# A change to a kernel

A Trainium2 kernel in raw Bass. Each change is traced through the code before it is run; then its result is given, and at the end why.

## The inputs

From the reference program:

~~~python
D_MODEL = 1024
BATCH = 1
SEQ = 512
DEPTH = 1
DEC_BATCH = 1
DEC_SEQ = 1024
PAST_LEN = 128
GRID_W = 64
N_ATTN_HEADS = 8
HEAD_DIM = 64
ATTN_WIDTH = N_ATTN_HEADS * HEAD_DIM
WIN_ROWS_MAX = 8
WIN_COLS = 16
CONV_WIDTH = D_MODEL - ATTN_WIDTH
CONV_GROUPS = 8
CONV_K = 31
IN_COLS = 3 * ATTN_WIDTH + 2 * CONV_WIDTH
N_EXPERTS = 16
EC_FACTOR = 2
D_EXPERT = 2816
N_MOD = 6
EPS = 1e-6
kernel_name = "hymba_na_conformer_ec_encoder"
_drawn_inputs = setup_inputs
def setup_inputs(seed: int = 0) -> dict:
    key = jax.random.key(seed)
    ks = jax.random.split(key, 24)
    f32 = jnp.float32
    nrm = lambda k, shape, s: (jax.random.normal(k, shape, f32) * s).astype(f32)
    return {
        "x_prompt": nrm(ks[0], (BATCH, SEQ, D_MODEL), 1.0),
        "x_sample": nrm(ks[1], (DEC_BATCH, DEC_SEQ, D_MODEL), 1.0),
        "c_prompt": nrm(ks[2], (BATCH, D_MODEL), 1.0),
        "c_sample": nrm(ks[3], (DEC_BATCH, D_MODEL), 1.0),
        "ada_w": nrm(ks[4], (D_MODEL, N_MOD * D_MODEL), 0.5 * D_MODEL ** -0.5),
        "ada_b": nrm(ks[5], (N_MOD * D_MODEL,), 0.01),
        "norm1_g": 1.0 + nrm(ks[6], (D_MODEL,), 0.01),
        "w_in": nrm(ks[7], (D_MODEL, IN_COLS), D_MODEL ** -0.5),
        "q_norm_g": 1.0 + nrm(ks[8], (HEAD_DIM,), 0.01),
        "k_norm_g": 1.0 + nrm(ks[9], (HEAD_DIM,), 0.01),
        "rpb": nrm(ks[10], (N_ATTN_HEADS, 2 * WIN_ROWS_MAX - 1, 2 * WIN_COLS - 1), 0.1),
        "conv_w": nrm(ks[11], (CONV_K, CONV_WIDTH), CONV_K ** -0.5),
        "conv_b": nrm(ks[12], (CONV_WIDTH,), 0.01),
        "conv_ln_g": 1.0 + nrm(ks[13], (CONV_WIDTH,), 0.01),
        "conv_ln_b": nrm(ks[14], (CONV_WIDTH,), 0.01),
        "w_out": nrm(ks[15], (D_MODEL, D_MODEL), D_MODEL ** -0.5),
        "norm2_g": 1.0 + nrm(ks[16], (D_MODEL,), 0.01),
        "w_router": nrm(ks[17], (D_MODEL, N_EXPERTS), D_MODEL ** -0.5),
        "w_gate": nrm(ks[18], (N_EXPERTS, D_MODEL, D_EXPERT), D_MODEL ** -0.5),
        "w_up": nrm(ks[19], (N_EXPERTS, D_MODEL, D_EXPERT), D_MODEL ** -0.5),
        "w_down": nrm(ks[20], (N_EXPERTS, D_EXPERT, D_MODEL), D_EXPERT ** -0.5),
    }
def setup_inputs(seed=0):
    import zlib
    import numpy as np
    out = dict(_drawn_inputs(seed))
    spreads = {}
    factors = {'ada_b': 6.957,
     'norm1_g': 8.0,
     'q_norm_g': 8.0,
     'k_norm_g': 8.0,
     'rpb': 8.0,
     'conv_b': 8.0,
     'conv_ln_g': 8.0,
     'conv_ln_b': 29.766,
     'norm2_g': 8.0}
    for name, (base, spread) in spreads.items():
        noise = np.random.default_rng([zlib.crc32(name.encode()), seed]).standard_normal(out[name].shape)
        drawn = base * np.exp(spread * noise) if base else spread * noise
        out[name] = jnp.asarray(drawn.astype(out[name].dtype))
    for name, factor in factors.items():
        out[name] = (out[name] * factor).astype(out[name].dtype)
    return out
~~~

## The kernel

This version passes the check below. Parts that the changes do not touch are left out, as marked.

~~~python
from contextlib import ExitStack
import numpy as np
import concourse.bass as bass
from concourse import mybir
F32 = mybir.dt.float32
F32R = mybir.dt.float32r
U32 = mybir.dt.uint32
ALU = mybir.AluOpType
ACT = mybir.ActivationFunctionType
AX = mybir.AxisListType
P = 128
D = 1024
KD = D // P
PROMPT, SAMPLE = 512, 1024
TOKENS = PROMPT + SAMPLE
TILES = TOKENS // P
NCH = TOKENS // 512
MODS = 6
HEADS, DH = 8, 64
WA = HEADS * DH
WC = D - WA
IN_COLS = 3 * WA + 2 * WC
GRID_W, WIN_ROWS, WIN_COLS = 64, 8, 16
CONV_K = 31
PAD = CONV_K // 2
EXPERTS, FACTOR, FF = 16, 2, 2816
EPS = 1e-6
CAP_P = FACTOR * PROMPT // EXPERTS
CAP_S = FACTOR * SAMPLE // EXPERTS
CAP = CAP_P + CAP_S
# ... lines 31 to 33 left out
Q_COLS, K_COLS = 16, 32
COL_BLOCKS = GRID_W // Q_COLS
KEY_COL0 = [min(max(Q_COLS * j - WIN_COLS // 2, 0), GRID_W - K_COLS) for j in range(COL_BLOCKS)]
ROW_SETS = [(0, 0, 0, 8, 8, 0), (PROMPT, 0, 0, 12, 16, 256), (PROMPT, 8, 4, 12, 16, 640)]
PATTERN = [0, 1, 1, 2]
BIAS_COLS = 1024
EARLY_GAP = 13216
BELOW_V, BELOW_QK, BELOW_BIAS_P = 6656, 5632, 4096
# ... lines 42 to 51 stand in the diff
    return 0 if group(tile) == 0 else 1 + (tile * P - PROMPT) // (SAMPLE // 2)
def program(nc, A, outs):
    g = ExitStack()
    sems = {}
    def sem(name):
        if name not in sems:
            sems[name] = g.enter_context(nc.semaphore(name))
        return sems[name]
    def dram(name, shape):
        return nc.dram_tensor(name, shape, F32, kind="Internal").ap()
    ada_d = dram("ada_d", [2, MODS * D])
    qk_d = dram("qk_d", [8, P, TOKENS])
    conv_d = dram("conv_d", [4, P, TOKENS])
    v_d = dram("v_d", [TOKENS, WA])
    xhat_d = dram("xhat_d", [TOKENS, D])
    y_d = [outs[0].rearrange("b l d -> (b l) d"), outs[1].rearrange("b l d -> (b l) d")]
    x_d = [A["x_prompt"].rearrange("b l d -> (b l) d"), A["x_sample"].rearrange("b l d -> (b l) d")]
    def rows_of(pair, t):
        r = t * P if group(t) == 0 else t * P - PROMPT
        return pair[group(t)][r:r + P, :]
    def sb(ctx, name, shape, dt=F32):
        return ctx.enter_context(nc.sbuf_tensor(name, shape, dt))
    def ps(ctx, name, shape):
        return ctx.enter_context(nc.psum_tensor(name, shape, F32))
    with g:
        ident = sb(g, "ident", [P, P])
# ... lines 78 to 82 left out
        modv = sb(g, "modv", [P, 2, 4, KD])
        a1 = sb(g, "a1", [P, 2, KD])
        a2 = sb(g, "a2", [P, 2, KD])
# ... lines 86 to 94 left out
        store_counts = front(nc, A, sem, sb, ps, ada_d, rows_of, x_d, qk_d, conv_d, v_d,
              ident, ones64, eps_col, vecs, convp, qkg, modv, a1, a2, bias_p, bias_s, qk0, v)
        affT = sb(g, "affT", [80, SAMPLE // 2])
        o_ctx = ExitStack()
        with o_ctx:
            attn = sb(o_ctx, "attn", [P, 4, TOKENS])
            with ExitStack() as beside:
                wo = sb(beside, "wo_split", [P, KD, 2, D], F32R)
                sb(beside, "below_conv3", [P, CONV_GAP])
                conv = sb(beside, "conv3", [P, NCH, 4, 512])
# ... lines 105 to 120 stand in the diff
MOD_TURN = {0: 1, 1: 2, 3: 3, 4: 4}
MOD_COUNT = {0: 2, 1: 4, 3: 6, 4: 8}
Z_COL0 = {"q": 0, "k": WA, "v": 2 * WA, "value": 3 * WA, "gate": 3 * WA + WC}
# ... lines 124 to 126 left out
CONV_DONE = [2 + (CONV_K * (j + 1) - 1) // TAPS_STEP for j in range(4)]
# ... lines 128 to 138 left out
def in_parts(jobs, s):
    late = [job for job in jobs[s] if job[0] == "mean" and CONV_DONE[job[1]] == s]
# ... lines 141 to 147 left out
def front(nc, A, sem, sb, ps, ada_d, rows_of, x_d, qk_d, conv_d, v_d,
          ident, ones64, eps_col, vecs, convp, qkg, modv, a1, a2, bias_p, bias_s, qk0, v):
    XR, WR, AR = 3, 3, 3
# ... lines 151 to 160 left out
    x_loaded = [sem(f"x_loaded{i}") for i in range(XR)]
# ... lines 162 to 191 left out
    with ExitStack() as c:
# ... lines 193 to 196 left out
        w_raw = sb(c, "w_raw", [P, WR, KD, P])
# ... lines 198 to 220 left out
        xt = view(AR * 4 * D, XR, D)
# ... lines 222 to 224 left out
        at = 6 * TOKENS
# ... lines 226 to 229 left out
        A_P, A_S = 0, PROMPT + 2 * PAD
# ... lines 231 to 241 left out
        def load_w(sp, ct):
# ... lines 243 to 245 left out
            col = Z_COL0[kind] + j * P
# ... lines 247 to 260 left out
        def conv_cols(n):
            at = A_P if n == 0 else A_S + (n - 1) * 512
# ... lines 263 to 265 left out
        with nc.Block() as block:
# ... lines 267 to 270 left out
            def _(sp):
# ... lines 272 to 318 left out
                for s in range(NZ + 3):
# ... lines 320 to 332 left out
                    while n < len(stores) and stores[n][0] == s:
                        _, what, i = stores[n]
# ... lines 335 to 367 left out
            def _(pe):
# ... lines 369 to 498 left out
            def _(act):
# ... lines 500 to 527 left out
                for k in range(KD):
                    for grp, cols in ((0, slice(0, PROMPT)), (1, slice(PROMPT, TOKENS))):
                        m = act.activation(h_hi[:, k, cols], xhT[:, k, cols], ACT.Identity,
                                           bias=modv[:, grp, 0, k:k + 1], scale=a1[:, grp, k:k + 1])
# ... lines 532 to 558 left out
                for s in range(NZ + 3):
# ... lines 560 to 593 left out
                    for j in range(4):
                        if s == LN_STEP[j] + 1:
                            act.wait_ge(ln_norm, NCH * (j + 1))
                            act.activation(acc[j % 2], acc[j % 2], ACT.Silu, bias=convp[:, j, CONV_K + 2:CONV_K + 3],
                                           scale=convp[:, j, CONV_K + 1:CONV_K + 2]).then_inc(ln_out, 1)
# ... lines 599 to 601 left out
            def _(pool):
# ... lines 603 to 622 left out
            def _(dve):
# ... lines 624 to 668 left out
                for s in range(1, NZ + 3):
# ... lines 670 to 698 left out
                    for job in jobs[s]:
# ... lines 700 to 704 left out
                        elif kind == "ss":
# ... lines 706 to 710 left out
                            dve.tensor_tensor(out, out, r, ALU.mult).then_inc(qk_out, 1)
                    if s < NZ:
                        kind, j = Z_TILES[s]
                        if kind == "value":
                            dve.wait_ge(z_done, s + 1)
                            dve.wait_ge(z_act, sum(acts[:s + 1]))
# ... lines 717 to 722 left out
                            dve.tensor_tensor(u[j % 2][:, U_S + PAD:U_S + PAD + SAMPLE], p1, sg[:, PROMPT:TOKENS],
                                              ALU.mult).then_inc(z_dve, 1)
    return [16 * sum(parts(stores[n]) for n in range(i, len(stores), 3)) for i in range(3)]
def conv_chunk(conv_d, n):
    return conv_d.rearrange("j p t -> p j t")[:, :, n * 512:(n + 1) * 512]
def load_v(sp, v, v_d, j, n0, n1, half, loaded):
    v_rows = v_d.rearrange("(n r c) d -> r c n d", r=4, c=GRID_W)
    cols = slice(half * (WA // 2), (half + 1) * (WA // 2))
    for r in range(4):
        sp.dma_start(v[r * K_COLS:(r + 1) * K_COLS, :, :].rearrange("p (n j) d -> p n j d", j=COL_BLOCKS)[:, n0:n1, j, cols],
                     v_rows[r, KEY_COL0[j]:KEY_COL0[j] + K_COLS, n0:n1, cols]).then_inc(loaded, 16)
def attend(nc, A, sem, sb, ps, store_counts, qk_d, v_d, ada_d, conv_d, ident, attn, bias_p, bias_s, qk0, v, conv, wo, mh, ml, gate1, wr, w_raw):
    NB = len(BLOCKS)
    UNITS = HEADS * NB
    PAIRS = UNITS // 2
# ... lines 738 to 740 left out
    bias_first = sem("bias_first_loaded")
    stored = [sem(f"z_stored{i}") for i in range(3)]
    bias_loaded = [sem(f"bias_loaded{i}") for i in range(4)]
# ... lines 744 to 753 stand in the diff
        qk = (qk0, qk1)
        sc = sb(c, "sc", [P, 2, 384])
# ... lines 756 to 762 left out
        bias = sb(c, "bias", [P, 4, 3, BIAS_COLS])
        psS = ps(c, "psSc", [P, 4, 512])
        psT = ps(c, "psPT", [P, 2, 512])
# ... lines 766 to 770 left out
        def bias_of(h, s, j):
            at, w = ROW_SETS[s][5], ROW_SETS[s][3] * K_COLS
# ... lines 773 to 778 left out
        with nc.Block() as block:
            @block.sync
            def _(sp):
                def heads(t, cols, loaded):
                    if t >= 2:
                        sp.wait_ge(s_done, 2 * NB * (t - 1))
                    for w in range(2):
                        sp.dma_start(qk[t % 2][:, w, cols], qk_d[4 * w + t][:, cols]).then_inc(loaded, 16)
                def biases(h):
                    if h >= 6:
                        sp.wait_ge(s_biased, 2 * NB * 2)
                    sp.dma_start(bias[:, (h - 2) % 4], A["bias"][h]).then_inc(bias_loaded[(h - 2) % 4], 16)
                for j in range(1, COL_BLOCKS):
                    load_v(sp, v, v_d, j, 0, 2, 0, v_loaded[j // 2])
                for j in range(COL_BLOCKS):
# ... lines 794 to 796 left out
                heads(1, slice(0, TOKENS), qk_loaded[1])
                biases(2)
                biases(3)
                sp.wait_ge(s_done, 2 * NB)
                for j in range(COL_BLOCKS):
                    load_v(sp, v, v_d, j, 0, 6, 1, v_loaded[3])
                for t in (2, 3):
                    heads(t, slice(0, TOKENS), qk_loaded[t])
# ... lines 805 to 811 stand in the diff
                    sp.dma_start(gate1[:, grp, :], ada_d[grp:grp + 1, 2 * D:3 * D].to_broadcast([P, D])).then_inc(gate_loaded, 16)
                sp.dma_start(wr[:, :, :], A["w_router"].rearrange("(k p) n -> p k n", k=KD)).then_inc(wr_loaded, 16)
            @block.tensor
            def _(pe):
                def scores(i):
                    h, b, s, j = unit(i)
                    t0, qr, kr, rows, _, _ = ROW_SETS[s]
# ... lines 819 to 823 left out
                    at = t0 + qr * GRID_W + j * P
# ... lines 825 to 835 left out
                def pv(u):
                    h, b, s, j = unit(2 * u)
                    t0, qr, kr, rows, _, _ = ROW_SETS[s]
# ... lines 839 to 842 left out
                    elif u == COL_BLOCKS:
                        pe.wait_ge(v_loaded[2], 16 * 4 * COL_BLOCKS)
# ... lines 845 to 864 left out
            def _(dve):
                for u in range(PAIRS + 4):
# ... lines 867 to 881 left out
                    if 1 <= u < PAIRS + 1:
# ... lines 883 to 887 left out
                        for i in (e, e + 1):
                            dve.tensor_scalar(pr[:, i % PR, 0:w], pr[:, i % PR, 0:w], rs[:, i % 4:i % 4 + 1], None,
                                              ALU.mult).then_inc(p_scaled, 1)
                    if u >= 4:
# ... lines 892 to 895 left out
                        out = attn[:, h // 2, t0 + qr * GRID_W:t0 + (qr + 8) * GRID_W].rearrange(
                            "p (r c) -> p r c", c=GRID_W)[:, :, j * Q_COLS:(j + 1) * Q_COLS]
# ... lines 898 to 906 stand in the diff
                        dve.wait_ge(w_hi_ready, k + 1)
                        dve.tensor_tensor(wo[:, k, 1, :], w_raw[:, k, :], wo[:, k, 0, :].bitcast(F32),
                                          ALU.subtract).then_inc(w_lo_ready, 1)
            @block.scalar
            def _(act):
                def w_hi(k):
                    act.wait_ge(w_loaded[k], 16)
                    act.activation(wo[:, k, 0, :], w_raw[:, k, :], ACT.Copy).then_inc(w_hi_ready, 1)
# ... lines 915 to 924 stand in the diff
                    if u < PAIRS:
                        w = ROW_SETS[unit(2 * u)[2]][3] * K_COLS
                        for i in (2 * u, 2 * u + 1):
# ... lines 928 to 932 left out
                            act.activation(pr[:, i % PR, 0:w], sc[:, i % 2, 0:w], ACT.Exp, bias=nm[:, i % 4:i % 4 + 1], scale=-1.0,
                                           accum_out=sm[:, i % 4:i % 4 + 1]).then_inc(p_ready, 1)
                    if u >= 2:
# ... lines 936 to 938 left out
                        if o >= 2:
                            act.wait_ge(o_done, o - 1)
# ... lines 941 to 950 stand in the diff
    m_hi, m_lo, mixed = sem("mix_hi"), sem("mix_lo"), sem("mixed")
    x_loaded = [sem(f"x3_loaded{i}") for i in range(XR)]
    gated, x1_ready, sq_done, ms_done, rt_done, r_done, xh_ready = (
        sem("gated"), sem("x1_ready"), sem("x1_sq"), sem("x1_ms"), sem("x1_rt"), sem("x1_rstd"), sem("xh_ready"))
    x1_stored = [sem(f"x1_stored{i}") for i in range(XR)]
    xh_stored = [sem(f"xh_stored{i}") for i in range(2)]
    xhT_done, h2_ready, logit_done, l_max, l_neg, l_exp, l_rec, aff_ready, aff_t, aff_out, wr_loaded, aff_zero = (
        sem("xhT_done"), sem("h2_ready"), sem("logit_done"), sem("l_max"), sem("l_neg"), sem("l_exp"), sem("l_rec"),
        sem("aff_ready"), sem("aff_turned"), sem("aff_out"), sem("w_router_loaded"), sem("aff_zero"))
# ... lines 960 to 966 stand in the diff
        af = small[:, 256:256 + 160].rearrange("p (a t) -> p a t", t=80)
        psO = ps(c, "psMix", [P, 4, 512])
        psT = ps(c, "psXT", [P, 2, 512])
        psL = ps(c, "psLog", [P, 2, 512])
        with nc.Block() as block:
# ... lines 972 to 978 stand in the diff
                            load_conv(n)
                    if s < TILES:
# ... lines 981 to 993 stand in the diff
                    sp.wait_ge(xh_stored[i], 16 * (TILES // 2))
            @block.gpsimd
            def _(pool):
                pool.memset(af[:, :, :], 0.0).then_inc(aff_zero, 1)
                pool.memset(affT[:, :], -1.0).then_inc(aff_zero, 1)
            @block.tensor
            def _(pe):
                def mix_part(s, n, ks):
                    for k in ks:
                        if s == 0 and n == 0:
                            pe.wait_ge(w_lo_ready, k + 1)
                        for i, (m, w) in enumerate(((mh, w_hi), (mh, w_lo), (ml, w_hi))):
# ... lines 1006 to 1023 left out
                def turn_affinities(t):
                    pe.wait_ge(aff_ready, t + 1)
                    if t >= 1:
                        pe.wait_ge(aff_out, t)
                    pe.transpose(psL[0:80, 1, 0:P], af[:, t % 2, :], ident[:, :]).then_inc(aff_t, 1)
# ... lines 1029 to 1033 left out
                pe.wait_ge(wr_loaded, 16)
                for s in range(1, TILES + 2):
                    if s < TILES:
                        pe.wait_ge(m_lo, s + 1)
                        if s >= 2:
                            pe.wait_ge(gated, s - 1)
# ... lines 1040 to 1042 left out
                    if s < TILES:
                        mix_part(s, 1, range(KD // 2))
                    if 1 <= s < TILES + 1:
                        turn(s - 1)
                    if s < TILES:
# ... lines 1048 to 1051 left out
            def _(act):
                def split(t):
                    if t >= 2:
# ... lines 1055 to 1061 stand in the diff
                    act.activation(w_hi[:, k, :], w_raw[:, k, :], ACT.Copy).then_inc(w_hi_ready, 1)
                for s in range(TILES + 2):
                    if 1 <= s < TILES + 1:
                        t = s - 1
                        act.wait_ge(x1_ready, t + 1)
                        act.activation(tg, xt[:, t % XR, :], ACT.Square,
# ... lines 1068 to 1070 left out
                    if s + 1 < TILES:
                        split(s + 1)
                    if s >= 2:
# ... lines 1074 to 1077 left out
                        act.activation(ex[:, t % 2, :], psL[:, 0, 0:EXPERTS], ACT.Exp, bias=lg[:, 1, t % 2:t % 2 + 1],
                                       accum_out=lg[:, 2, t % 2:t % 2 + 1]).then_inc(l_exp, 1)
                    if 1 <= s < TILES + 1:
                        t = s - 1
                        act.wait_ge(xhT_done, t + 1)
                        if t >= 2:
# ... lines 1084 to 1096 stand in the diff
                for k in range(2, KD):
                    dve.wait_ge(w_hi_ready, k + 1)
                    dve.tensor_tensor(w_lo[:, k, :], w_raw[:, k, :], w_hi[:, k, :].bitcast(F32),
                                      ALU.subtract).then_inc(w_lo_ready, 1)
                dve.wait_ge(gate_loaded, 32)
                dve.wait_ge(aff_zero, 2)
                def logits_front(t):
                    dve.wait_ge(logit_done, t + 1)
                    dve.reduce_max(lg[:, 0, t % 2:t % 2 + 1], psL[:, 0, 0:EXPERTS], AX.X).then_inc(l_max, 1)
                    dve.wait_ge(l_max, t + 1)
                    dve.tensor_scalar(lg[:, 1, t % 2:t % 2 + 1], lg[:, 0, t % 2:t % 2 + 1], -1.0, None, ALU.mult).then_inc(l_neg, 1)
                def logits_back(t):
# ... lines 1109 to 1123 stand in the diff
                        dve.wait_ge(mixed, t + 1)
                        dve.wait_ge(x_loaded[t % XR], 16 * (t // XR + 1))
# ... lines 1126 to 1132 stand in the diff
                        keep_affinities(s - 3)
                    if s == TILES:
                        logits_front(s - 2)
                    if 1 <= s < TILES + 1:
                        t = s - 1
                        dve.wait_ge(sq_done, t + 1)
                        dve.tensor_scalar(st[:, 1, t:t + 1], st[:, 0, t:t + 1], 1.0 / D, EPS, ALU.mult, ALU.add).then_inc(ms_done, 1)
                        dve.wait_ge(rt_done, t + 1)
                        dve.reciprocal(st[:, 3, t:t + 1], st[:, 2, t:t + 1]).then_inc(r_done, 1)
                        dve.wait_ge(r_done, t + 1)
                        if t >= 2:
# ... lines 1144 to 1159 stand in the diff
    flipped, merged = sem("second_half_flipped"), sem("halves_merged")
    gate_loaded = sem("gate2_loaded")
    gu_loaded = [sem(f"w_gu_loaded{i}") for i in range(RING_GU)]
# ... lines 1163 to 1170 left out
    xp_rest = sem("xg_p_rest_zeroed")
# ... lines 1172 to 1177 left out
    with ExitStack() as c:
# ... lines 1179 to 1190 left out
        sl = sb(c, "sl", [P, 2, CAP])
        hid = sb(c, "hid", [P, 2, CAP])
        hs = sb(c, "hs", [P, HS, 2 * CAP], F32R)
# ... lines 1194 to 1201 stand in the diff
        keep = sb(c, "keep", [P, 3, EXPERTS])
        gsel = sb(c, "gsel", [P, 48])
        isel = sb(c, "isel", [P, 48], U32)
        iall = sb(c, "iall", [P, EXPERTS], U32)
        gnow = sb(c, "gnow", [P, 2])
        inow = sb(c, "inow", [P, 2, 4], U32)
        psG = ps(c, "psG", [P, 4, 512])
        psY = ps(c, "psY", [P, 4, 512])
        def e_at(ap, e):
            return ap[bass.ds(e, 1)]
        w_gu = A["w_gu"]
        w_dn = A["w_down"].rearrange("e (c t p) d -> e c p t d", c=CHUNKS, t=2)
        with nc.Block() as block:
            @block.sync
            def _(sp):
                sp.dma_start(flip[:, :], A["flip"]).then_inc(gate_loaded, 16)
                for grp in range(2):
                    sp.dma_start(gate2[:, grp, :], ada_d[grp:grp + 1, 5 * D:6 * D].to_broadcast([P, D])).then_inc(gate_loaded, 16)
# ... lines 1220 to 1240 left out
                loads(0, True)
                with sp.Fori(1, EXPERTS) as e:
                    loads(e, False)
# ... lines 1244 to 1252 stand in the diff
                def turn(k, bank):
                    pe.transpose(psG[:, bank, 2 * CAP:2 * CAP + P], xg_s[:, k * P:(k + 1) * P], ident[:, :])
# ... lines 1255 to 1261 stand in the diff
                pe.wait_ge(g_loaded_s, 16)
                for k in range(KD):
                    mm = pe.transpose(psG[:, k // 4, (k % 4) * P:(k % 4 + 1) * P], xg_s[:, k * P:(k + 1) * P], ident[:, :])
# ... lines 1265 to 1318 left out
            def _(pool):
# ... lines 1320 to 1324 left out
                def lists(e, slot):
                    pool.tensor_copy(inow[:, slot, 0:1], isel[:, bass.ds(e, 1)])
                    pool.tensor_copy(inow[:, slot, 2:3], isel[:, bass.ds(e, 1)])
                    pool.tensor_copy(inow[:, slot, 3:4], isel[:, bass.ds(e + 32, 1)])
                    pool.tensor_copy(inow[:, slot, 1:2], iall[:, bass.ds(e, 1)]).then_inc(idx_now, 1)
                def scatter(e):
                    pool.wait_ge(y_scaled, 3 * e + 3)
                    pool.sem_inc(pool_steps)
                    pool.indirect_dma_start(out=y_d[1], out_offset=bass.IndirectOffsetOnAxis(ap=inow[:, 0, 3:4], axis=0),
                                            in_=ye[:, :], in_offset=None, compute_op=ALU.add).then_inc(y_sent_s, 16)
                    pool.indirect_dma_start(out=y_d[0], out_offset=bass.IndirectOffsetOnAxis(ap=inow[0:CAP_P, 0, 2:3], axis=0),
# ... lines 1336 to 1343 stand in the diff
                    pool.wait_ge(g_loaded_s, 16 * (e + 1))
                    pool.wait_ge(g_loaded_p, 16 * (e + 1))
# ... lines 1346 to 1353 left out
                    if not last:
                        gather(inow[0:CAP_P, 1, 0:1], inow[:, 1, 1:2])
# ... lines 1356 to 1364 left out
            def _(act):
                def stage(k, bank):
                    for grp, b, cols in ((1, bank, slice(0, P)), (0, bank + 1, slice(P, CAP))):
                        m = act.activation(xst[:, k, cols], psG[:, b, 2 * CAP:2 * CAP + cols.stop - cols.start], ACT.Identity,
                                           bias=modv[:, grp, 2, k:k + 1], scale=a2[:, grp, k:k + 1])
                    m.then_inc(xs_ready, 1)
                def hi(e, i, m):
# ... lines 1372 to 1376 left out
                    act.activation(w_hi[:, i % 2, m], raw_gu[:, s, m, i % 2], ACT.Copy).then_inc(gu_hi, 1)
# ... lines 1378 to 1394 left out
                def step(e, i, first, last):
# ... lines 1396 to 1416 left out
                    act.activation(hs[:, i % HS, 0:CAP], hid[:, a, :], ACT.Copy).then_inc(hid_hi, 1)
# ... lines 1418 to 1430 left out
                for k in range(KD):
                    if k % 4 == 0:
                        act.wait_ge(x_turned, k + 4)
                    act.activation(xst[:, k, 0:P], psG[:, k // 4, (k % 4) * P:(k % 4 + 1) * P], ACT.Identity,
                                   bias=modv[:, 1, 2, k:k + 1], scale=a2[:, 1, k:k + 1]).then_inc(xs_ready, 1)
                act.wait_ge(merged, 6)
                xsplit(0)
                for e in range(EXPERTS):
                    expert(e, e == 0, e == EXPERTS - 1)
# ... lines 1440 to 1460 stand in the diff
                dve.tensor_tensor(gsel[:, 32:48], first[:, 0, :], second[:, 0, :], ALU.max)
                dve.tensor_scalar(keep[:, 1, :], second[:, 1, :], float(SAMPLE // 2), None, ALU.add).then_inc(merged, 1)
                dve.wait_ge(merged, 2)
                dve.tensor_tensor(keep[:, 2, :], first[:, 1, :], keep[:, 1, :], ALU.subtract).then_inc(merged, 1)
                dve.wait_ge(merged, 3)
                dve.tensor_tensor(keep[:, 2, :], keep[:, 2, :], keep[:, 0, :], ALU.mult).then_inc(merged, 1)
# ... lines 1467 to 1469 left out
                dve.tensor_scalar(iall[:, :], keep[:, 1, :], float(PROMPT), None, ALU.add)
                dve.tensor_copy(isel[:, 32:48], keep[:, 1, :]).then_inc(sel_ready, 1)
                def lo(e, i, m):
                    dve.wait_ge(gu_hi, 2 * (e * FT + i) + m + 1)
                    dve.tensor_tensor(w_lo[:, i % 2, m], raw_gu[:, (i // 2) % RING_GU, m, i % 2],
                                      w_hi[:, i % 2, m].bitcast(F32), ALU.subtract).then_inc(gu_lo, 1)
                def lo_down(e, i):
                    dve.wait_ge(dn_hi, e * FT + i + 1)
                    dve.tensor_tensor(d_lo[:, i % DS], raw_dn[:, (i // 2) % RING_DN, i % 2],
                                      d_hi[:, i % DS].bitcast(F32), ALU.subtract).then_inc(dn_lo, 1)
                def xsplit(e):
                    dve.wait_ge(x_hi, e + 1)
                    dve.tensor_tensor(xe[:, :, 1, :], xst[:, :, :], xe[:, :, 0, :].bitcast(F32), ALU.subtract).then_inc(x_lo, 1)
                def y_out(e):
                    dve.wait_ge(pool_steps, 2 * e + 1)
                    dve.tensor_copy(gnow[:, 0:1], gsel[:, bass.ds(e, 1)])
                    dve.tensor_copy(gnow[:, 1:2], gsel[:, bass.ds(e + 32, 1)]).then_inc(y_scaled, 1)
# ... lines 1487 to 1491 left out
                    dve.tensor_tensor(yp[:, :], psY[0:CAP_P, 2:4, :].rearrange("p a b -> p (a b)"), yp[:, :], ALU.add).then_inc(y_scaled, 1)
# ... lines 1493 to 1545 left out
    for t0, qr0, kr0, rows, grid_rows, at in ROW_SETS:
# ... lines 1547 to 1576 left out
def kernel(**inputs):
# ... lines 1578 to 1584 left out
    outs = [nc.dram_tensor(f"out_{i}", s, mybir.dt.from_np(np.dtype(d)), kind="ExternalOutput").ap()
# ... lines 1586 to 1589 left out
~~~

## The check

Each version is built for the chip and then run in the instruction-level simulator with its race detector on. The run must end, and the outputs must be finite and agree with the reference within bounds. A version can fail by a data race, a semaphore race, a deadlock, NaN or inf, wrong values, a read of memory that it has not written, or a refusal by the build. The simulator fills memory that was never written with NaN and refuses most reads of bytes that still belong to an earlier tile. The race detector takes semaphore waits and drains, with what follows from them, as order. Queue order serves between TensorE's matmuls and transposes, except in the row-tile case below; on another engine it does not order a compute instruction's write after an earlier compute instruction's read, whatever the distance. It also counts as data races, when nothing orders them, two engines on one PSUM bank and 32-partition quadrant, reads included; two matmuls from different row tiles of one tiling mode into one bank and quadrant; and two Pool instructions in which different Q7 cores both read or both write the same 16 partitions, the cores being counted from each operand's start partition. A wait on an engine's compute instruction covers its earlier compute instructions. Most reads of SBUF or PSUM bytes last written under another tensor's name are refused, padding included.

## Change 1, to the kernel above

~~~diff
--- before.py
+++ after.py
@@ -42,10 +42,16 @@
 QK_GAP, ATTEND_GAP = 232, 3328
 CONV_GAP = 1536
 X3_GAP = 512
-ML_GAP = 3072
+ML_GAP = 512
 SMALL = 832
+BELOW_VALS = 50624
 BLOCKS = [(s, j) for s in range(3) for j in range(COL_BLOCKS)]
 V_ROWS = [(0, 0), (0, 4), (PROMPT, 0), (PROMPT, 4), (PROMPT, 8), (PROMPT, 12)]
+MIX_ORDER = list(range(PROMPT // P, TILES)) + list(range(PROMPT // P))
+CHUNK_ORDER = [MIX_ORDER[4 * n] // 4 for n in range(TILES // 4)]
+ROUNDS = CAP_S // 8
+ROUNDS_AT = {TILES - 2: (1, 1), TILES - 1: (1, 2), TILES: (0, 3)}
+EARLY_ROUNDS = sum(a + b for a, b in ROUNDS_AT.values())
 def group(tile):
     return 0 if tile * P < PROMPT else 1
 def routed_set(tile):
@@ -105,16 +111,22 @@
                 mh = sb(beside, "mh", [P, 2, KD, P], F32R)
                 sb(beside, "below_x3", [P, X3_GAP])
                 xt = sb(beside, "x3", [P, 3, D])
+                h2 = sb(beside, "h2", [P, 2, KD, P])
+                affP = sb(beside, "affP", [EXPERTS, PROMPT])
                 sb(beside, "below_ml", [P, ML_GAP])
                 ml = sb(beside, "ml", [P, 2, KD, P], F32R)
                 gate1 = sb(beside, "gate1", [P, 2, D])
                 wr = sb(beside, "wr", [P, KD, EXPERTS])
                 small = sb(beside, "mix_small", [P, SMALL])
                 w_raw = sb(beside, "wo_raw", [P, KD, D])
+            with ExitStack() as late:
+                sb(late, "below_vals", [P, BELOW_VALS - 6656])
+                vals = sb(late, "vals", [80, CAP_S])
+                idxu = sb(late, "idxu", [80, CAP_S], U32)
             attend(nc, A, sem, sb, ps, store_counts, qk_d, v_d, ada_d, conv_d, ident, attn, bias_p, bias_s, qk0, v, conv, wo, mh, ml, gate1, wr, w_raw)
             mix(nc, A, sem, sb, ps, rows_of, x_d, y_d, conv_d, xhat_d, ident, eps_col, modv, a2, affT, attn,
-                conv, wo, mh, ml, gate1, wr, w_raw, xt, small)
-        experts(nc, A, sem, sb, ps, y_d, ada_d, xhat_d, ident, modv, a2, affT)
+                conv, wo, mh, ml, gate1, wr, w_raw, xt, h2, small, affP, vals, idxu)
+        experts(nc, A, sem, sb, ps, y_d, ada_d, xhat_d, ident, modv, a2, affT, vals, idxu)
 Z_TILES = [("gate", 0), ("value", 0), ("gate", 1), ("value", 1), ("q", 0), ("k", 0), ("v", 0),
            ("gate", 2), ("value", 2), ("q", 1), ("k", 1), ("gate", 3), ("value", 3), ("v", 1), ("q", 2), ("k", 2),
            ("v", 2), ("q", 3), ("k", 3), ("v", 3)]
@@ -744,10 +756,10 @@
     s_done, s_biased, p_ready, p_scaled = (
         sem("s_done"), sem("s_biased"), sem("p_ready"), sem("p_scaled"))
     pT_done, pT_out, o_done, r_ready, o_out = sem("pT_done"), sem("pT_out"), sem("o_done"), sem("r_ready"), sem("o_out")
-    conv_loaded, gate_loaded, wr_loaded = sem("conv_loaded0"), sem("gate1_loaded"), sem("w_router_loaded")
+    conv_loaded, gate_loaded, wr_loaded = sem(f"conv_loaded{CHUNK_ORDER[0]}"), sem("gate1_loaded"), sem("w_router_loaded")
     w_loaded = [sem(f"w_out_loaded{i}") for i in range(KD)]
     w_hi_ready, w_lo_ready, m_hi, m_lo = sem("w_out_hi"), sem("w_out_lo"), sem("mix_hi"), sem("mix_lo")
-    PROMPT_OUT = PAIRS - NB + COL_BLOCKS
+    FIRST = slice(MIX_ORDER[0] * P, (MIX_ORDER[0] + 1) * P)
     with ExitStack() as c:
         sb(c, "beside_v", [P, len(V_ROWS) * COL_BLOCKS * WA])
         qk1 = sb(c, "qk1", [P, 2, TOKENS])
@@ -805,7 +817,7 @@
                     biases(2 * t)
                     biases(2 * t + 1)
                 sp.wait_ge(s_biased, 2 * NB * 3)
-                sp.dma_start(conv[:, 0, :, :], conv_chunk(conv_d, 0)).then_inc(conv_loaded, 16)
+                sp.dma_start(conv[:, 0, :, :], conv_chunk(conv_d, CHUNK_ORDER[0])).then_inc(conv_loaded, 16)
                 for k in range(KD):
                     sp.dma_start(w_raw[:, k, :], A["w_out"][k * P:(k + 1) * P, :]).then_inc(w_loaded[k], 16)
                 for grp in range(2):
@@ -898,9 +910,10 @@
                         dve.tensor_copy(out, psO[:, o % 2, 0:P].rearrange("p (r c) -> p r c", c=Q_COLS)).then_inc(o_out, 1)
                     if u == PAIRS - 2:
                         dve.wait_ge(m_hi, 1)
-                        dve.tensor_tensor(ml[:, 0, 0:4], attn[:, :, 0:P], mh[:, 0, 0:4].bitcast(F32), ALU.subtract)
-                    if u == PAIRS - 1:
-                        dve.tensor_tensor(ml[:, 0, 4:8], conv[:, 0, :, 0:P], mh[:, 0, 4:8].bitcast(F32),
+                        dve.tensor_tensor(ml[:, 0, 4:8], conv[:, 0, :, 0:P], mh[:, 0, 4:8].bitcast(F32), ALU.subtract)
+                    if u == PAIRS:
+                        dve.wait_ge(m_hi, 2)
+                        dve.tensor_tensor(ml[:, 0, 0:4], attn[:, :, FIRST], mh[:, 0, 0:4].bitcast(F32),
                                           ALU.subtract).then_inc(m_lo, 1)
                     if u in (PAIRS, PAIRS + 1):
                         k = u - PAIRS
@@ -915,10 +928,10 @@
                 for u in range(PAIRS + 2):
                     if u == PAIRS - 3:
                         act.wait_ge(conv_loaded, 16)
-                        act.activation(mh[:, 0, 4:8], conv[:, 0, :, 0:P], ACT.Copy)
-                    if u == PAIRS - 2:
-                        act.wait_ge(o_out, PROMPT_OUT)
-                        act.activation(mh[:, 0, 0:4], attn[:, :, 0:P], ACT.Copy).then_inc(m_hi, 1)
+                        act.activation(mh[:, 0, 4:8], conv[:, 0, :, 0:P], ACT.Copy).then_inc(m_hi, 1)
+                    if u == PAIRS:
+                        act.wait_ge(o_out, PAIRS - COL_BLOCKS)
+                        act.activation(mh[:, 0, 0:4], attn[:, :, FIRST], ACT.Copy).then_inc(m_hi, 1)
                     if u >= PAIRS:
                         act.wait_ge(o_done, PAIRS - COL_BLOCKS)
                         w_hi(u - PAIRS)
@@ -941,10 +954,20 @@
                         act.activation(pT[:, o % 2, 0:n, :, :].rearrange("p m w q -> p w m q"),
                                        psT[:, :, 0:n * P].rearrange("p w (m q) -> p w m q", q=P), ACT.Copy).then_inc(pT_out, 1)
                 w_hi(2)
+def top_round(dve, vals, idxu, affT, r, top_v, top_i, top_d):
+    sl8 = slice(8 * r, 8 * r + 8)
+    if r:
+        dve.wait_ge(top_d, r)
+    dve.max(vals[:, sl8], affT[:, :]).then_inc(top_v, 1)
+    dve.wait_ge(top_v, r + 1)
+    dve.max_index(idxu[:, sl8], vals[:, sl8], affT[:, :]).then_inc(top_i, 1)
+    dve.wait_ge(top_i, r + 1)
+    dve.match_replace(affT[:, :], vals[:, sl8], affT[:, :], -2.0).then_inc(top_d, 1)
 def mix(nc, A, sem, sb, ps, rows_of, x_d, y_d, conv_d, xhat_d, ident, eps_col, modv, a2, affT, attn,
-        conv, wo, mh, ml, gate1, wr, w_raw, xt, small):
+        conv, wo, mh, ml, gate1, wr, w_raw, xt, h2, small, affP, vals, idxu):
     XR = 3
-    conv_loaded = [sem(f"conv_loaded{i}") for i in range(NCH)]
+    top_v, top_i, top_d = sem("top_vals"), sem("top_idx"), sem("top_drop")
+    conv_loaded = [sem(f"conv_loaded{i}") for i in CHUNK_ORDER]
     gate_loaded = sem("gate1_loaded")
     w_loaded = [sem(f"w_out_loaded{i}") for i in range(KD)]
     w_hi_ready, w_lo_ready = sem("w_out_hi"), sem("w_out_lo")
@@ -960,7 +983,6 @@
     with ExitStack() as c:
         w_hi, w_lo = wo[:, :, 0, :], wo[:, :, 1, :]
         tg, xh = w_raw[:, XR, :], w_raw[:, XR + 1:XR + 3, :]
-        h2 = w_raw[:, XR + 3:XR + 5, :].rearrange("p a (k t) -> p a k t", k=KD)
         st = small[:, 0:4 * TILES].rearrange("p (a t) -> p a t", t=TILES)
         lg = small[:, 64:72].rearrange("p (a t) -> p a t", t=2)
         ex = small[:, 128:128 + 2 * EXPERTS].rearrange("p (a t) -> p a t", t=EXPERTS)
@@ -972,7 +994,7 @@
             @block.sync
             def _(sp):
                 def load_conv(n):
-                    sp.dma_start(conv[:, n, :, :], conv_chunk(conv_d, n)).then_inc(conv_loaded[n], 16)
+                    sp.dma_start(conv[:, n, :, :], conv_chunk(conv_d, CHUNK_ORDER[n])).then_inc(conv_loaded[n], 16)
                 for s in range(TILES + 2):
                     if s == 1:
                         for n in range(1, NCH):
@@ -981,13 +1003,13 @@
                         if s >= XR:
                             sp.wait_ge(x1_stored[s % XR], 16 * (s // XR))
                             sp.wait_ge(xh_ready, s - XR + 1)
-                        sp.dma_start(xt[:, s % XR, :], rows_of(x_d, s)).then_inc(x_loaded[s % XR], 16)
+                        sp.dma_start(xt[:, s % XR, :], rows_of(x_d, MIX_ORDER[s])).then_inc(x_loaded[s % XR], 16)
                     if s >= 2:
                         t = s - 2
                         sp.wait_ge(x1_ready, t + 1)
-                        sp.dma_start(rows_of(y_d, t), xt[:, t % XR, :]).then_inc(x1_stored[t % XR], 16)
+                        sp.dma_start(rows_of(y_d, MIX_ORDER[t]), xt[:, t % XR, :]).then_inc(x1_stored[t % XR], 16)
                         sp.wait_ge(xh_ready, t + 1)
-                        sp.dma_start(xhat_d[t * P:(t + 1) * P, :], xh[:, t % 2, :]).then_inc(xh_stored[t % 2], 16)
+                        sp.dma_start(xhat_d[MIX_ORDER[t] * P:(MIX_ORDER[t] + 1) * P, :], xh[:, t % 2, :]).then_inc(xh_stored[t % 2], 16)
                 for i in range(XR):
                     sp.wait_ge(x1_stored[i], 16 * (TILES // XR))
                 for i in range(2):
@@ -1055,7 +1077,8 @@
                         act.wait_ge(mixed, t - 1)
                     if t % 4 == 0:
                         act.wait_ge(conv_loaded[t // 4], 16)
-                    act.activation(mh[:, t % 2, 0:4], attn[:, :, t * P:(t + 1) * P], ACT.Copy)
+                    at = MIX_ORDER[t] * P
+                    act.activation(mh[:, t % 2, 0:4], attn[:, :, at:at + P], ACT.Copy)
                     act.activation(mh[:, t % 2, 4:8], conv[:, t // 4, :, t % 4 * P:(t % 4 + 1) * P], ACT.Copy).then_inc(m_hi, 1)
                 for k in range(3, KD):
                     act.wait_ge(w_loaded[k], 16)
@@ -1084,13 +1107,15 @@
                             act.wait_ge(logit_done, t - 1)
                         for k in range(KD):
                             m = act.activation(h2[:, t % 2, k, :], psT[:, k // 4, (k % 4) * P:(k % 4 + 1) * P], ACT.Identity,
-                                               bias=modv[:, group(t), 2, k:k + 1], scale=a2[:, group(t), k:k + 1])
+                                               bias=modv[:, group(MIX_ORDER[t]), 2, k:k + 1],
+                                               scale=a2[:, group(MIX_ORDER[t]), k:k + 1])
                         m.then_inc(h2_ready, 1)
             @block.vector
             def _(dve):
                 def split(t):
-                    dve.wait_ge(m_hi, t + 1)
-                    dve.tensor_tensor(ml[:, t % 2, 0:4], attn[:, :, t * P:(t + 1) * P], mh[:, t % 2, 0:4].bitcast(F32),
+                    at = MIX_ORDER[t] * P
+                    dve.wait_ge(m_hi, t + 2)
+                    dve.tensor_tensor(ml[:, t % 2, 0:4], attn[:, :, at:at + P], mh[:, t % 2, 0:4].bitcast(F32),
                                       ALU.subtract)
                     dve.tensor_tensor(ml[:, t % 2, 4:8], conv[:, t // 4, :, t % 4 * P:(t % 4 + 1) * P], mh[:, t % 2, 4:8].bitcast(F32),
                                       ALU.subtract).then_inc(m_lo, 1)
@@ -1109,15 +1134,23 @@
                     dve.wait_ge(l_exp, t + 1)
                     dve.reciprocal(lg[:, 3, t % 2:t % 2 + 1], lg[:, 2, t % 2:t % 2 + 1]).then_inc(l_rec, 1)
                     dve.wait_ge(l_rec, t + 1)
-                    at = 32 * routed_set(t)
+                    at = 32 * routed_set(MIX_ORDER[t])
                     if t >= 2:
                         dve.wait_ge(aff_t, t - 1)
                     dve.tensor_scalar(af[:, t % 2, at:at + EXPERTS], ex[:, t % 2, :], lg[:, 3, t % 2:t % 2 + 1], None,
                                       ALU.mult).then_inc(aff_ready, 1)
                 def keep_affinities(t):
-                    at, col = 32 * routed_set(t), (t % 4) * P
+                    at, cols = 32 * routed_set(MIX_ORDER[t]), slice((t % 4) * P, (t % 4 + 1) * P)
                     dve.wait_ge(aff_t, t + 1)
-                    dve.tensor_copy(affT[at:at + EXPERTS, col:col + P], psL[at:at + EXPERTS, 1, 0:P]).then_inc(aff_out, 1)
+                    out = affT[at:at + EXPERTS, cols] if at else affP[:, cols]
+                    dve.tensor_copy(out, psL[at:at + EXPERTS, 1, 0:P]).then_inc(aff_out, 1)
+                taken = [0]
+                def rounds(s, place):
+                    for _ in range(ROUNDS_AT.get(s, (0, 0))[place]):
+                        if taken[0] == 0:
+                            dve.wait_ge(aff_out, SAMPLE // P)
+                        top_round(dve, vals, idxu, affT, taken[0], top_v, top_i, top_d)
+                        taken[0] += 1
                 for s in range(TILES + 3):
                     if 1 <= s < TILES + 1:
                         t = s - 1
@@ -1126,7 +1159,7 @@
                         if t >= 1:
                             dve.wait_ge(sq_done, t)
                         dve.tensor_tensor(tg, psO[:, 2 * (t % 2):2 * (t % 2) + 2, :].rearrange("p a b -> p (a b)"),
-                                          gate1[:, group(t), :], ALU.mult).then_inc(gated, 1)
+                                          gate1[:, group(MIX_ORDER[t]), :], ALU.mult).then_inc(gated, 1)
                         dve.wait_ge(gated, t + 1)
                         dve.tensor_tensor(xt[:, t % XR, :], xt[:, t % XR, :], tg, ALU.add).then_inc(x1_ready, 1)
                     if s >= 3:
@@ -1144,16 +1177,20 @@
                             dve.wait_ge(xhT_done, t - 1)
                             dve.wait_ge(xh_stored[t % 2], 16 * (t // 2))
                         dve.tensor_scalar(xh[:, t % 2, :], xt[:, t % XR, :], st[:, 3, t:t + 1], None, ALU.mult).then_inc(xh_ready, 1)
+                        rounds(s, 0)
                     if s + 1 < TILES:
                         split(s + 1)
                     if 2 <= s < TILES + 2:
                         if s != TILES:
                             logits_front(s - 2)
                         logits_back(s - 2)
-def experts(nc, A, sem, sb, ps, y_d, ada_d, xhat_d, ident, modv, a2, affT):
+                        rounds(s, 1)
+                dve.wait_ge(aff_out, TILES)
+                dve.wait_ge(top_d, EARLY_ROUNDS)
+                dve.tensor_copy(affT[0:EXPERTS, :], affP[:, :])
+def experts(nc, A, sem, sb, ps, y_d, ada_d, xhat_d, ident, modv, a2, affT, vals, idxu):
     RING_GU, RING_DN = 3, 3
     HS, DS = 4, 3
-    ROUNDS = CAP_S // 8
     AHEAD, BEHIND = 2, 2
     top_v, top_i, top_d = sem("top_vals"), sem("top_idx"), sem("top_drop")
     idx_f, tT_done, sel_ready = sem("idx_float"), sem("top_turned"), sem("sel_ready")
@@ -1194,8 +1231,6 @@
         ye = sb(c, "ye", [P, D])
         yp = sb(c, "yp", [CAP_P, D])
         gate2 = sb(c, "gate2", [P, 2, D])
-        vals = sb(c, "vals", [80, CAP_S])
-        idxu = sb(c, "idxu", [80, CAP_S], U32)
         idxf = sb(c, "idxf", [80, CAP_S])
         flip = sb(c, "flip", [P, P])
         top = sb(c, "top", [P, 2, 80])
@@ -1244,9 +1279,13 @@
             @block.tensor
             def _(pe):
                 pe.wait_ge(top_v, ROUNDS)
-                pe.transpose(psG[:, 0, 0:80], vals[:, :], ident[0:80, 0:80]).then_inc(tT_done, 1)
+                own = slice(CAP_S - CAP_P, CAP_S)
+                pe.transpose(psG[:, 0, 0:80], vals[:, :], ident[0:80, 0:80])
+                pe.transpose(psG[0:CAP_P, 3, 0:EXPERTS], vals[0:EXPERTS, own], ident[0:EXPERTS, 0:EXPERTS]).then_inc(tT_done, 1)
                 pe.wait_ge(idx_f, 1)
-                pe.transpose(psG[:, 1, 0:80], idxf[:, :], ident[0:80, 0:80]).then_inc(tT_done, 1)
+                pe.transpose(psG[:, 1, 0:80], idxf[:, :], ident[0:80, 0:80])
+                pe.transpose(psG[0:CAP_P, 3, EXPERTS:2 * EXPERTS], idxf[0:EXPERTS, own],
+                             ident[0:EXPERTS, 0:EXPERTS]).then_inc(tT_done, 1)
                 pe.wait_ge(gate_loaded, 48)
                 pe.wait_ge(merged, 1)
                 pe.matmul(psG[:, 2, 0:2 * EXPERTS], flip[:, :], top[:, :, 64:80], start=True, stop=True).then_inc(flipped, 1)
@@ -1255,7 +1294,7 @@
                     pe.transpose(psG[:, bank + 1, 2 * CAP:2 * CAP + P], xg_p[:, k * P:(k + 1) * P],
                                  ident[:, :]).then_inc(x_turned, 1)
                 pe.wait_ge(sel_ready, 1)
-                pe.wait_ge(xp_rest, 1)
+                pe.wait_ge(xp_rest, 3)
                 pe.wait_ge(g_loaded_p, 16)
                 for k in range(KD):
                     pe.transpose(psG[:, 2 + k // 4, (k % 4) * P:(k % 4 + 1) * P], xg_p[:, k * P:(k + 1) * P], ident[:, :])
@@ -1336,8 +1375,12 @@
                                             in_=yp[:, :], in_offset=None, compute_op=ALU.add).then_inc(y_sent_p, 16)
                     pool.wait_ge(y_sent_s, 16 * (e + 1))
                     pool.wait_ge(y_sent_p, 16 * (e + 1))
+                pool.memset(gsel[:, :], 0.0).then_inc(xp_rest, 1)
+                pool.wait_ge(xp_rest, 1)
+                pool.memset(isel[:, :], 0).then_inc(xp_rest, 1)
+                pool.wait_ge(xp_rest, 2)
                 pool.memset(xg_p[CAP_P:P, :], 0.0).then_inc(xp_rest, 1)
-                pool.wait_ge(xp_rest, 1)
+                pool.wait_ge(xp_rest, 3)
                 pool.wait_ge(sel_ready, 1)
                 gather(isel[0:CAP_P, 0:1], iall[:, 0:1])
                 def expert(e, last):
@@ -1440,21 +1483,15 @@
                 yhalf(EXPERTS - 1)
             @block.vector
             def _(dve):
-                for r in range(ROUNDS):
-                    sl8 = slice(8 * r, 8 * r + 8)
-                    if r:
-                        dve.wait_ge(top_d, r)
-                    dve.max(vals[:, sl8], affT[:, :]).then_inc(top_v, 1)
-                    dve.wait_ge(top_v, r + 1)
-                    dve.max_index(idxu[:, sl8], vals[:, sl8], affT[:, :]).then_inc(top_i, 1)
-                    dve.wait_ge(top_i, r + 1)
-                    dve.match_replace(affT[:, :], vals[:, sl8], affT[:, :], -2.0).then_inc(top_d, 1)
+                for r in range(EARLY_ROUNDS, ROUNDS):
+                    top_round(dve, vals, idxu, affT, r, top_v, top_i, top_d)
                 dve.tensor_copy(idxf[:, :], idxu[:, :]).then_inc(idx_f, 1)
                 dve.wait_ge(tT_done, 2)
                 dve.tensor_copy(top[:, :, :], psG[:, 0:2, 0:80]).then_inc(merged, 1)
                 dve.wait_ge(merged, 1)
-                dve.tensor_copy(gsel[:, 0:EXPERTS], top[:, 0, 0:EXPERTS])
-                dve.tensor_copy(isel[:, 0:EXPERTS], top[:, 1, 0:EXPERTS])
+                dve.wait_ge(xp_rest, 3)
+                dve.tensor_copy(gsel[0:CAP_P, 0:EXPERTS], psG[0:CAP_P, 3, 0:EXPERTS])
+                dve.tensor_copy(isel[0:CAP_P, 0:EXPERTS], psG[0:CAP_P, 3, EXPERTS:2 * EXPERTS])
                 first, second = top[:, :, 32:48], psG[:, 2, 0:2 * EXPERTS].rearrange("p (a e) -> p a e", a=2)
                 dve.wait_ge(flipped, 1)
                 dve.tensor_tensor(keep[:, 0, :], first[:, 0, :], second[:, 0, :], ALU.is_ge)
~~~

### Trace

1. Hunks in order.
- Constants: `ML_GAP` 512, `BELOW_VALS`, `MIX_ORDER`, `CHUNK_ORDER`, `ROUNDS_AT`.
- Program: `h2` and `affP` enter the `beside` stack. `vals` and `idxu` enter a new `late` stack.
- Attend: the first mix tile becomes tokens 512:640, `m_hi` is raised twice, and the halves of `ml[:, 0]` swap order.
- `top_round` is a new helper.
- Mix: tiles run in `MIX_ORDER`, prompt affinities go to `affP`, top-k rounds run early, and a final copy fills `affT[0:16]`.
- Experts, PE: two more transposes into `psG` bank 3, and `xp_rest` 3.
- Experts, Pool: memsets of `gsel` and `isel`.
- Experts, DVE: the remaining rounds, then prompt lists read from bank 3.

2. Constants. `MIX_ORDER` = 4..11, 0..3 and `CHUNK_ORDER` = [1, 2, 0]. `CAP_S` = 128 gives `ROUNDS` = 16. `EARLY_ROUNDS` = 2+3+3 = 8, so rounds 8..15 fill columns 64:128 of `vals`. `own` is slice(64, 128). These agree.

3. Does `ml` move? Old gap 3072; new 2048 (`h2`) + 512 (`affP`) + 512 = 3072 words. `ml` through `w_raw` keep their addresses and the stack's peak is unchanged.

4. Where is `vals`? Measured from the end of `attn`, `w_raw` starts at 16384+1536+6144+2048+512+3072+2048+512+512+2048+2048+128+832 = 37824 words. `vals` starts at 50624-6656 = 43968, which is 6144 words into `w_raw`, the start of slot 6. `idxu` follows, so both fill 256 words of that slot. Mix uses slot 3 (`tg`) and slots 4 and 5 (`xh`); `h2` has left slots 6 and 7. Is the weight read of slot 6 over? ACT's is covered by DVE's `w_hi_ready` wait. DVE's own read raises `w_lo_ready`, PE waits on it for every k, and DVE then waits on `mixed` long before s=10. Ordered.

5. Do expert buffers reach `vals`? From the indexing: `raw_gu` 12288, `w_hi`/`w_lo` 8192, `raw_dn` 6144, `d_hi`/`d_lo` 6144, `xst` 1536, `xe` 3072, `low`/`gu` 1536, `xg_*` 2048, `sl`/`hid` 768, `hs` 1536, `ye`/`yp` 2048, `gate2` 2048, and under 700 of small ones. That is about 48,000 words, with `affT` about 48,500, below 50,624. The declarations of several are left out, but the margin is about 2,200 words.

6. Attend, ACT. `m_hi` becomes 1 at u=45 from conv, chunk 1, columns 0:128, which is tile 4. At u=48 ACT waits `o_out` >= 48-4 = 44. With 12 pairs per head pair, pairs 40..43 are row set 1 of the last heads, sample rows 0..7. Tokens 512:640 are rows 0 and 1, so the data is complete.

7. Can that wait hang? DVE raises `o_out` to 44 at u=47 (o=43), before its own wait `m_hi` 2 at u=48. Pair 43 needs `pT_out` from ACT's u=45, and DVE's scaling at u=47 needs ACT's u=46. ACT already waits `o_done` 44 at u=48. No cycle appears in the printed lines.

8. `ml[:, 0, 4:8]` is now written at u=46, formerly 47. Is something live beneath? DVE's `m_hi` 1 follows ACT's `conv_loaded` wait, and that DMA followed `s_biased` 72, so biases of heads up to 5 are finished. The attend declarations that would place heads 6 and 7 exactly are partly left out. The neighbouring `ml[:, 0, 0:4]` was already written at u=46, and `gate1` just above is loaded after `s_biased` 72. Nothing printed puts a live tensor between. `m_lo` rises once, after both halves.

9. Mix counts. `m_hi` enters at 2; ACT `split(1)` makes 3 and DVE waits t+2 = 3; at t=11 both are 13. `m_lo` still reaches t+1. `conv_loaded` entries follow `CHUNK_ORDER`, so conv slot t//4 holds the right chunk. x, y, xhat, gate and modulation indices all use `MIX_ORDER[t]`.

10. Early rounds. At s=10 `keep_affinities(7)` runs before `rounds(10, 0)`, which waits `aff_out` >= 8. All sample columns are in rows 32:48 and 64:80; other rows hold -1 from the memset behind `aff_zero` 2. Each round chains `top_v`, `top_i` and `top_d` waits, which cover read-after-write and write-after-read on DVE. Later keeps, t=8..11, write `affP`, not `affT`.

11. End of mix. The wait on `aff_out` 12 covers `affP`, and `top_d` 8 covers the last replace. The copy [16, 512] to [16, 512] has no increment, and round 8 reads `affT` in the next block with only `top_d` 8. Is this ordered? The block exit separates them; the earlier code likewise crossed from an unwaited final keep to an unwaited first `max` on that boundary. The Trainium skill's "VectorE: DVE Perf Modes" warns that the pipeline flush alone does not make a same-engine read safe, so the closing fact is the block's drain and barrier, not DVE's queue.

12. Prompt rows: early rounds select -1 fillers into columns 0:64. The copy replaces all 512 values, and rounds 8..15 take exactly 64 prompt values with their indices. Rows 16:32 and 48:64 remain defined, so the [80, 128] transposes see no NaN.

13. Bank 3. Transposes of [16, 64] land in `psG[0:64, 3, 0:16]` and 16:32; the identity [16, 16] fits. Both operands start at partition 0, so no different row tile. DVE reads after `tT_done` 2 while PE's flip matmul writes bank 2. PE returns to bank 3 only after `sel_ready`, raised after both DVE copies. The Trainium skill's "PSUM — Partial Sum Buffer" makes a bank and quadrant the unit of collision; the two engines never share one here.

14. Pool memsets. `gsel`, then wait 1, `isel`, wait 2, `xg_p[64:128]`. The start partition changes from 0 to 64, and a wait stands between. DVE waits `xp_rest` 3 before every write to these arrays. Rows 64:128 of the prompt columns become 0, a valid index and gate. PE's wait rises to 3. No cycle: Pool's memsets precede its `sel_ready` wait.

15. New `h2` is written whole by ACT before PE reads it, and only in mix. `affP` is written on 16 partitions and read on those 16. Both are read under their own names.

16. The riskiest accesses are `vals` over slot 6 of `w_raw`, closed by the `w_hi_ready` wait and the `w_lo_ready`/`mixed` chain, and the unsignalled `affT` copy, closed by the block boundary. No fault was found; the forecast is a pass, with residual doubt over the left-out attend and expert declarations.

Verdict before the run: it passes the check (chance of passing: 84 in 100).

### Result

The version passed the check. It also gave the right result on a Trainium2 chip.

## Why change 1 passed

A near version failed with a data race:

~~~text
RaceCondition: Serialization hazard (Pool instruction with Q7 core 4 writing SBUF partitions 64-79 then Pool instruction with Q7 core 0 writing SBUF partitions 64-79): the earlier instruction is Pool instruction #18 and engine Pool is only synchronized with Pool instructions through #16 when the current instruction issues; two Q7 cores both reading, or both writing, the same 16 SBUF partitions at the same time can corrupt data and hang the Pool engine (seen on trn2 hardware). Make the Pool engine wait for the earlier instruction's completion before it issues the current one.
Earlier instruction:
I-24440 :  PL Memset out=[dt.uint32@isel_set:[[48, 128], [1, 48]]] mode=Const constant=0 
[cut]
~~~

From that version to this one:

~~~diff
--- before.py
+++ after.py
@@ -1295,5 +1295,5 @@
                                  ident[:, :]).then_inc(x_turned, 1)
                 pe.wait_ge(sel_ready, 1)
-                pe.wait_ge(xp_rest, 1)
+                pe.wait_ge(xp_rest, 3)
                 pe.wait_ge(g_loaded_p, 16)
                 for k in range(KD):
@@ -1376,8 +1376,10 @@
                     pool.wait_ge(y_sent_s, 16 * (e + 1))
                     pool.wait_ge(y_sent_p, 16 * (e + 1))
-                pool.memset(gsel[:, :], 0.0)
-                pool.memset(isel[:, :], 0)
+                pool.memset(gsel[:, :], 0.0).then_inc(xp_rest, 1)
+                pool.wait_ge(xp_rest, 1)
+                pool.memset(isel[:, :], 0).then_inc(xp_rest, 1)
+                pool.wait_ge(xp_rest, 2)
                 pool.memset(xg_p[CAP_P:P, :], 0.0).then_inc(xp_rest, 1)
-                pool.wait_ge(xp_rest, 1)
+                pool.wait_ge(xp_rest, 3)
                 pool.wait_ge(sel_ready, 1)
                 gather(isel[0:CAP_P, 0:1], iall[:, 0:1])
@@ -1488,5 +1490,5 @@
                 dve.tensor_copy(top[:, :, :], psG[:, 0:2, 0:80]).then_inc(merged, 1)
                 dve.wait_ge(merged, 1)
-                dve.wait_ge(xp_rest, 1)
+                dve.wait_ge(xp_rest, 3)
                 dve.tensor_copy(gsel[0:CAP_P, 0:EXPERTS], psG[0:CAP_P, 3, 0:EXPERTS])
                 dve.tensor_copy(isel[0:CAP_P, 0:EXPERTS], psG[0:CAP_P, 3, EXPERTS:2 * EXPERTS])
~~~

The easiest place to break is the run of Pool memsets in `experts`. `pool.memset(isel[:, :], 0)` starts at partition 0, so core 4 writes partitions 64-79. `pool.memset(xg_p[CAP_P:P, :], 0.0)` starts at partition 64, so core 0 writes those same partitions, though in another buffer. Different bytes do not help, because the hazard goes by core and partition, not by address.

In this version the `isel` memset raises `xp_rest` to 2, and `pool.wait_ge(xp_rest, 2)` stands before the `xg_p` memset. The near version had neither. Its message names `isel_set` as the earlier instruction, #18, with Pool synchronized only through #16, and names core 4 against core 0 on partitions 64-79.

The rule comes from the message. The Trainium skill's "GPSIMD Engine Reference" gives the ground: consecutive Pool instructions are not a barrier between Q7 cores.

The two added increments lift the final count to 3. PE and DVE therefore wait for `xp_rest` 3, and DVE writes `gsel` and `isel` only after every memset. The wait for 1 separates two memsets that both start at partition 0, where the cores match.

The trace in hindsight. The forecast was right. Step 14 decided it: the start partition goes from 0 to 64 "and a wait stands between". It did not spell out core 4 against core 0, and step 16 ranked other accesses as riskier.



Step 5 rests on expert shapes inferred from indexing, since several declarations are left out; step 8 rests on unseen attend declarations; step 11 rests on how a block ends, which no printed line shows. The pass settles these for the simulator: no overlap, stale read or unordered `affT` copy was reported. The chip run gave the right result, which by itself proves no ordering.

To carry over. When a Pool memset is added ahead of another Pool instruction with a different start partition, count the Q7 cores from each start and look for a completion wait between the two, even when the buffers differ; then recount every wait on the semaphore that gained increments.
